# A change to a kernel

A Trainium2 kernel in raw Bass for eight cores. Each change is traced through the code before it is run; then its result is given, and at the end why.

## The inputs

From the reference program:

~~~python
D_MODEL = 1024
BATCH = 8
SEQ = 4096
DEPTH = 1
CHUNK = 64
Q_BLOCK = 128
N_MEM = 256
HEAD_DIM = 64
A_HEADS = 4
A_QK_DIM = HEAD_DIM
A_V_DIM = 2 * HEAD_DIM
B_HEADS = 8
B_DIM = HEAD_DIM
B_LEFT_CHUNKS = 8
B_BAND = B_LEFT_CHUNKS + 1
REL_CLIP = 128
C_HEADS = 4
C_DIM = 128
D_FF = 2816
ROPE_THETA = 10000.0
EPS = 1e-6
NEG = -1e30
N_BRANCH = 3
A_Q = A_HEADS * 2 * A_QK_DIM
A_V = A_HEADS * A_V_DIM
B_W = B_HEADS * B_DIM
C_W = C_HEADS * C_DIM
BRANCH_W = 512
IN_COLS = 2 * A_Q + A_V + 3 * B_W + C_W
def setup_inputs(seed: int = 0) -> dict:
    key = jax.random.key(seed)
    ks = iter(jax.random.split(key, 40))
    L, D, F = DEPTH, D_MODEL, D_FF
    def w(shape, fan_in):
        return jax.random.normal(next(ks), shape, jnp.float32) * (fan_in ** -0.5)
    def gain(shape):
        return 1.0 + 0.01 * jax.random.normal(next(ks), shape, jnp.float32)
    def small(shape, s):
        return s * jax.random.normal(next(ks), shape, jnp.float32)
    return {
        "x": jax.random.normal(next(ks), (BATCH, SEQ, D), jnp.float32),
        "mem": jax.random.normal(next(ks), (BATCH, N_MEM, D), jnp.float32),
        "ffn1_norm": gain((L, D)),
        "ffn1_wg": w((L, D, F), D),
        "ffn1_wu": w((L, D, F), D),
        "ffn1_wd": w((L, F, D), F),
        "mix_norm": gain((L, D)),
        "w_in": w((L, D, IN_COLS), D),
        "a_q_norm": gain((L, A_QK_DIM)),
        "a_k_norm": gain((L, A_QK_DIM)),
        "a_lambda": small((L, 4, A_QK_DIM), 0.1),
        "a_sub_norm": gain((L, A_V_DIM)),
        "b_q_norm": gain((L, B_DIM)),
        "b_k_norm": gain((L, B_DIM)),
        "b_rel_bias": small((L, B_HEADS, 2 * REL_CLIP + 1), 0.1),
        "mem_norm": gain((L, D)),
        "w_mem_kv": w((L, D, 2 * C_W), D),
        "c_q_norm": gain((L, C_DIM)),
        "c_k_norm": gain((L, C_DIM)),
        "w_gate": w((L, D, N_BRANCH * D), D),
        "b_gate": small((L, N_BRANCH * D), 0.01),
        "w_branch": w((L, N_BRANCH, BRANCH_W, D), BRANCH_W),
        "w_out": w((L, D, D), D),
        "ffn2_norm": gain((L, D)),
        "ffn2_wg": w((L, D, F), D),
        "ffn2_wu": w((L, D, F), D),
        "ffn2_wd": w((L, F, D), F),
        "final_norm": gain((L, D)),
    }
~~~

## The kernel

This version passes the check below. Parts that the changes do not touch are left out, as marked.

~~~python
import math
from contextlib import ExitStack
import numpy as np
import concourse.bass as bass
import concourse.mybir as mybir
from concourse.bass_utils import run_bass_kernel_spmd
F32 = mybir.dt.float32
BF16 = mybir.dt.bfloat16
AF = mybir.ActivationFunctionType
ALU = mybir.AluOpType
AX = mybir.AxisListType.X
D = 1024
SEQ = 4096
NMEM = 256
DFF = 2816
NFC = DFF // 128
T = 512
EPS = 1e-6
NSLOT = 4
SLOTW = 4096
LA = 6
LAMBDA_INIT = 0.8 - 0.6 * math.exp(-0.3 * 0)
PV_FFN1, PV_MIX, PV_FFN2, PV_FIN, PV_MEMN = 0, 8, 16, 24, 32
# ... lines 24 to 30 left out
CM_INV1024, CM_BD64, CM_C128, CM_ONES, CM_IDENT, CM_ROT, CM_MASKA, CM_ONESL, CM_ONESR, CM_SEL0, CM_SEL1 = range(11)
NCM = 11
NEG = -30000.0
SM_NEGLAM, SM_GSUB, SM_EPS, SM_ONE = 0, 1, 2, 8
CSCALE = 128.0 ** -0.5
# ... lines 36 to 60 left out
    for nm, w in units:
# ... lines 62 to 64 left out
UNITS, UOFF, WALLW = build_units()
# ... lines 66 to 97 left out
    wall = np.empty((128, WALLW), np.float32)
    for nm, w in UNITS:
# ... lines 100 to 128 left out
    cm = np.zeros((128, NCM, 128), np.float32)
# ... lines 130 to 149 left out
    pos = np.arange(S, dtype=np.float32)
# ... lines 151 to 159 left out
    bt = rel[:, idx]
    return np.ascontiguousarray(bt.transpose(1, 0, 2)).astype(np.float32)
class Dry:
    def then_inc(self, sem, value=1):
        return self
    def wait_ge(self, sem, value):
        return self
    def matmul(self, *a, **k):
        return self
    def activation(self, *a, **k):
        return self
    def copy(self, *a, **k):
        return self
    def mul(self, *a, **k):
        return self
    def tensor_tensor(self, *a, **k):
        return self
    def scalar_tensor_tensor(self, *a, **k):
        return self
# ... lines 179 to 188 left out
    def dma_start(self, *a, **k):
        return self
# ... lines 191 to 194 left out
    def wait_ge(self, name, sem, value):
        if value > self.seen.get(name, 0):
            self.seen[name] = value
            self.e.wait_ge(sem, value)
# ... lines 199 to 214 left out
    def sig(self, name, *key):
        n = self.count[name] = self.count.get(name, 0) + 1
        assert self.dry or self.value[(name, *key)] == n
        self.value[(name, *key)] = n
        return self._sem(name), 1
    def dsig(self, name, *key):
        n = self.count[name] = self.count.get(name, 0) + 16
        assert self.dry or self.value[(name, *key)] == n
        self.value[(name, *key)] = n
        return self._sem(name), 16
    def at(self, name, *key):
        return name, self._sem(name), (self.value.get((name, *key), 1) if self.dry else self.value[(name, *key)])
    def vacant(self, key, bank):
        b, n = self.need[bank]
        self.bank[key] = (bank, self.tenants[bank])
        self.tenants[bank] += 1
        self.need[bank] = (bank, self.tenants[bank])
        return f"free{b}", self._sem(f"free{b}"), n
# ... lines 233 to 237 left out
    def filled(self, key):
        return self.sig(f"full{self.bank[key][0]}", key)
    def full(self, key):
        return self.at(f"full{self.bank[key][0]}", key)
    def release(self, key):
        return self._sem(f"free{self.bank[key][0]}"), 1
    def released(self, key):
        b, n = self.bank.get(key, (0, 0))
        return f"free{b}", self._sem(f"free{b}"), n + 1
# ... lines 247 to 253 left out
    def take(self):
        b = self.banks[self.n % len(self.banks)]
        self.n += 1
        return b
JOBS = [(nm, i) for nm in ("ak", "av", "aq", "bk", "bv", "bq", "cq") for i in range(4)]
ROPED = ("ak", "aq")
TOKEN_MAJOR = ("av", "bv")
FM = [i for i, (nm, _) in enumerate(JOBS) if nm not in TOKEN_MAJOR]
RP = [i for i, (nm, _) in enumerate(JOBS) if nm in ROPED]
JOB = {j: i for i, j in enumerate(JOBS)}
JOB_CM = {"ak": CM_BD64, "aq": CM_BD64, "bk": CM_BD64, "bq": CM_BD64, "cq": CM_C128}
JOB_PV = {"ak": PV_AK, "aq": PV_AQ, "bk": PV_BK, "bq": PV_BQ, "cq": PV_CQ}
def build_program(S=SEQ, debug=False):
    NT = S // T
# ... lines 268 to 270 left out
    memT = nc.dram_tensor("memT", [D, NMEM], F32, kind="ExternalInput").ap()
    wall = nc.dram_tensor("wall", [128, WALLW], F32, kind="ExternalInput").ap()
    pvec_d = nc.dram_tensor("pvec", [128, NPV], F32, kind="ExternalInput").ap()
    cmat_d = nc.dram_tensor("cmat", [128, NCM * 128], F32, kind="ExternalInput").ap()
    cos_d = nc.dram_tensor("cosT", [128, S], F32, kind="ExternalInput").ap()
    sin_d = nc.dram_tensor("sinT", [128, S], F32, kind="ExternalInput").ap()
    btab_d = nc.dram_tensor("btab", [128, 8, 640], F32, kind="ExternalInput").ap()
    outT = nc.dram_tensor("outT", [D, S], F32, kind="ExternalOutput").ap()
    scr = nc.dram_tensor("scr", [128, WALLW], BF16, kind="Internal").ap()
# ... lines 280 to 286 left out
    x_sb = sb("x_sb", [128, 8, T], F32)
    hT = sb("hT", [128, 8, T], BF16)
    U = sb("U", [128, 24, T], BF16)
    wring = sb("wring", [128, NSLOT, SLOTW], BF16)
    cos_sb = sb("cos_sb", [128, T], F32)
    sin_sb = sb("sin_sb", [128, T], F32)
    BT = sb("BT", [128, 8, 640], BF16)
    mkT = sb("mkT", [128, 4, NMEM], BF16)
    mvc = sb("mvc", [128, 2, 4, AVW], BF16)
    cm = sb("cm", [128, NCM, 128], BF16)
# ... lines 297 to 301 left out
    ftmp = sb("ftmp", [128, 6, T], F32)
    etmp = sb("etmp", [128, 6, T], BF16)
    qn = sb("qn", [128, 2, T], BF16)
    psall = es.enter_context(nc.psum_tensor("psall", [128, 8, 512], F32))
    ps = [psall[:, i, :] for i in range(8)]
    def hid(fc):
        return U[:, fc, :]
    def C(i, m=128):
        return cm[:, i, 0:m]
# ... lines 311 to 321 left out
    ERING, BLAG = 7, 3
# ... lines 323 to 328 left out
    def a_weighted(t):
        nkb = 4 * t + 4
        plan, done = [], 0
# ... lines 332 to 343 left out
        plan[-1] += range(done, 4 * nkb)
        return plan
    Uf = U[:, 8:24, :].bitcast(F32).rearrange("p (k a) c -> p k (a c)", a=2)
    xflat = x_sb[:, :, :].rearrange("p a b -> p (a b)")
# ... lines 348 to 358 left out
    def gain(col):
        return pv[:, col:col + 1]
# ... lines 361 to 364 left out
    def job_dst(t, nm, i):
        if nm == "ak":
            return akT[:, i, t * T:(t + 1) * T]
        if nm == "aq":
            return aqT(i)
        if nm == "bk":
            return bkT[:, i, (t % 2) * T:(t % 2) * T + T]
        if nm == "bq":
            return bqT(i)
        if nm == "cq":
            return cqT(i)
        if nm == "av":
            return avc[:, t * 4 + i, :, 0:128]
        return bvc[:, (t * 4 + i) % 8, :, 0:64]
    per_tile = [f"ffn1_up{i}" for i in range(11)] + [f"ffn1_dn{dc}" for dc in range(8)]
    per_tile += ["in_ak", "in_av", "in_aq", "in_bk", "in_bv", "in_bq", "in_cq"]
    for dc in range(8):
        per_tile.append(f"gate{dc}")
        if dc % 2 == 0:
# ... lines 384 to 393 stand in the diff
    NORM_GAIN = (PV_FFN1, PV_MIX, PV_FFN2, PV_FIN)
    def b_blocks(t):
        return list(range(max(0, 4 * t - 4), 4 * t + 4))
    def b_cols(t, j):
# ... lines 398 to 400 left out
        return [(cc, j) for cc in range(4) for j in b_blocks(t)]
    def bank_of(key):
        return ps[V.bank[key][0]]
    def tick(tails):
# ... lines 405 to 418 stand in the diff
        def stat_mm(t, n, kc, square, bank=7):
            key = ("st", t, n)
            if kc == 0:
                q.wait_ge(*vacant(key, bank))
            mm = e.matmul(ps[bank][:, :], C(CM_INV1024), square, start=(kc == 0), stop=(kc == 7), skip_group_check=True)
            if kc == 7:
# ... lines 425 to 446 stand in the diff
                q.wait_ge(*vacant(key, b := nb.take()))
                q.wait_ge(*at("mksq", h))
                e.matmul(ps[b][:, 0:NMEM], C(CM_C128), sqh[:, h % 2, 0:NMEM], start=True, stop=True).then_inc(*filled(key))
            unit_end[i] = ("mk", 3)
            i = unit("mv")
            for mb in range(2):
# ... lines 453 to 459 stand in the diff
        def ffn(t, f):
            nb = Rotation(range(7))
            n_in, n_out = (0, 1) if f == 1 else (2, 3)
            for fc in range(NFC):
                if fc % 2 == 0:
                    i = unit(f"ffn{f}_up{fc // 2}")
                for part in range(2):
                    key = ("gu"[part], t, f, fc)
                    q.wait_ge(*vacant(key, b := nb.take()))
                    for kc in range(8):
                        q.wait_ge(*at("h", t, n_in, kc))
                        mm = e.matmul(ps[b][:, :], Wv(i, ((2 * (fc % 2) + part) * 8 + kc) * 128, 128), hT[:, kc, :],
                                      start=(kc == 0), stop=(kc == 7))
                    mm.then_inc(*filled(key))
                unit_end[i] = key
                if f == 1 and fc == 0 and t > 0:
                    q.wait_ge(*at("xsq", t - 1, 3, 7))
                    stat_mm(t - 1, 3, 7, U[:, 23, :])
            nb.over(range(6))
            for dc in range(8):
                i = unit(f"ffn{f}_dn{dc}")
                key = ("dn", t, f, dc)
                q.wait_ge(*vacant(key, b := nb.take()))
                for fc in range(NFC):
                    q.wait_ge(*released(("u", t, f, fc)))
                    mm = e.matmul(ps[b][:, :], Wv(i, fc * 128, 128), hid(fc), start=(fc == 0), stop=(fc == NFC - 1))
                mm.then_inc(*filled(key))
                unit_end[i] = key
                if dc >= 1:
                    q.wait_ge(*at("xsq", t, n_out, dc - 1))
                    stat_mm(t, n_out, dc - 1, U[:, 22 + (dc - 1) % 2, :])
                if f == 2 and t + 1 < NT and dc in (0, 2):
# ... lines 492 to 494 left out
            if f == 1 or t + 1 == NT:
                q.wait_ge(*at("xsq", t, n_out, 7))
                stat_mm(t, n_out, 7, U[:, 23, :])
# ... lines 498 to 503 stand in the diff
                    if ci == 0:
                        slot[nm] = unit(f"in_{nm}")
                    i = slot[nm]
                    key = ("pj", t, step)
                    q.wait_ge(*vacant(key, b := nb.take()))
                    for kc in range(8):
                        q.wait_ge(*at("h", t, 1, kc))
                        if nm in TOKEN_MAJOR:
                            mm = e.matmul(ps[b][:, :], hT[:, kc, ci * 128:(ci + 1) * 128], Wv(i, kc * 512, 512),
                                          start=(kc == 0), stop=(kc == 7))
                        else:
                            mm = e.matmul(ps[b][:, :], Wv(i, (ci * 8 + kc) * 128, 128), hT[:, kc, :],
                                          start=(kc == 0), stop=(kc == 7))
                    mm.then_inc(*filled(key))
                    unit_end[i] = key
                if step - 1 in FM:
                    key = ("hs", t, step - 1)
                    q.wait_ge(*vacant(key, b := nb.take()))
                    q.wait_ge(*at("hsq", t, step - 1))
                    e.matmul(ps[b][:, :], C(JOB_CM[JOBS[step - 1][0]]), sqh[:, FM.index(step - 1) % 2, :],
                             start=True, stop=True).then_inc(*filled(key))
                if step - 2 in RP:
                    key = ("rt", t, step - 2)
                    q.wait_ge(*vacant(key, b := nb.take()))
                    q.wait_ge(*released(("pj", t, step - 2)))
                    e.matmul(ps[b][:, :], C(CM_ROT), qn[:, RP.index(step - 2) % 2, :],
                             start=True, stop=True).then_inc(*filled(key))
        def a_tail(t, h, nb):
# ... lines 532 to 534 left out
            q.wait_ge(*vacant(key, b := nb.take()))
            q.wait_ge(*at("onorm", t, h))
            for qb in range(4):
                mm = e.matmul(ps[b][:, qb * 128:qb * 128 + 128], onorm[:, qb, :], C(CM_IDENT), start=(qb == 0),
                              stop=(qb == 3), skip_group_check=True)
            mm.then_inc(*filled(key))
            yield
        def attention_a(t, tails, nb):
# ... lines 543 to 545 left out
            def weighted(n):
# ... lines 547 to 554 left out
                for comp in range(2):
                    E = a_exp(n, comp)
                    q.wait_ge(*released(("aS", t, h, j, comp)))
                    for qb in range(qb0, 4):
                        g = 4 * comp + qb
                        mm = e.matmul(ps[g // 3][:, (g % 3) * 129:(g % 3) * 129 + 129], E[:, qb * 128:qb * 128 + 128],
# ... lines 561 to 564 left out
            for n, (h, j) in enumerate(order):
# ... lines 566 to 573 left out
                for comp in range(2):
                    rows = slice(comp * 64, comp * 64 + 64)
                    mm = e.matmul(ps[bs[comp]][:, c0:T], akT[rows, h, j * 128:(j + 1) * 128], aqT(h)[rows, c0:T],
                                  start=True, stop=not diag, skip_group_check=True)
                    if diag:
                        mm = e.matmul(ps[bs[comp]][:, c0:c0 + 128], C(CM_IDENT), C(CM_MASKA), start=False,
# ... lines 580 to 602 left out
        def attention_b(t, tails):
# ... lines 604 to 622 left out
            for n, (cc, j) in enumerate(order):
# ... lines 624 to 629 left out
                for half in range(2):
                    rows = slice(half * 64, half * 64 + 64)
                    mm = e.matmul(ps[b + half][:, 0:c1 - c0], bkT[rows, cc, (j % 8) * 128:(j % 8 + 1) * 128],
# ... lines 633 to 647 left out
        def attention_c(t, tails):
            nb = Rotation((4, 5, 6, 7))
            q.wait_ge(*at("mones"))
            q.wait_ge(*released(("mv", 1)))
            for step in range(6):
# ... lines 653 to 664 left out
                if 1 <= step < 5:
# ... lines 666 to 669 left out
                    for mb in range(2):
                        q.wait_ge(*released(("cS", t, h, mb)))
                        for qb in range(4):
                            mm = e.matmul(ps[bo + qb // 2][:, (qb % 2) * 129:(qb % 2) * 129 + 129],
# ... lines 674 to 676 left out
                if step >= 2:
                    h = step - 2
                    turn(("ctr", t, h), (h % 2) * 2, qn[:, h % 2, :], released(("cO", t, h)))
        def gates(t):
            nb = Rotation(range(7))
            for dc in range(8):
# ... lines 683 to 685 left out
                for n in range(3):
                    key = ("pg", t, dc, n)
                    q.wait_ge(*vacant(key, b := nb.take()))
                    for kc in range(8):
                        mm = e.matmul(ps[b][:, :], Wv(i, (n * 8 + kc) * 128, 128), hT[:, kc, :],
                                      start=(kc == 0), stop=(kc == 7))
                    mm.then_inc(*filled(key))
                unit_end[i] = key
                for n in range(3):
                    key = ("pb", t, dc, n)
                    q.wait_ge(*vacant(key, b := nb.take()))
                    for kc in range(4):
                        if n == 0:
                            q.wait_ge(*released(("otr", t, kc)))
                        else:
                            q.wait_ge(*released((("btr", "ctr")[n - 1], t, kc)))
                        mm = e.matmul(ps[b][:, :], Wv(ib, (((dc % 2) * 3 + n) * 4 + kc) * 128, 128), oT(n, kc),
                                      start=(kc == 0), stop=(kc == 3))
                    mm.then_inc(*filled(key))
                unit_end[ib] = key
            for dc in range(8):
# ... lines 707 to 709 left out
                q.wait_ge(*vacant(key, b := nb.take()))
                for kc in range(8):
                    q.wait_ge(*at("y", t, kc))
                    mm = e.matmul(ps[b][:, :], Wv(i, ((dc % 4) * 8 + kc) * 128, 128), yT(kc),
                                  start=(kc == 0), stop=(kc == 7))
                mm.then_inc(*filled(key))
                unit_end[i] = key
                if dc >= 1:
                    q.wait_ge(*at("xsq", t, 2, dc - 1))
# ... lines 719 to 725 stand in the diff
                    q.wait_ge(*at("x0sq" + "ad"[kc % 2], t, kc))
# ... lines 727 to 732 stand in the diff
            attention_c(t, tails)
            gates(t)
            ffn(t, 2)
    def act_program(e):
        q = Waits(e)
# ... lines 738 to 761 stand in the diff
                e.activation(out=sqh[:, h % 2, 0:NMEM], in_=bank_of(key)[:, 0:NMEM], func=AF.Square,
                             scale=1.0).then_inc(*sig("mksq", h))
                q.wait_ge(*full(("mkst", h)))
                if h >= 2:
                    q.wait_ge(*released(("mk", h - 2)))
                rstd(ftmp[:, h % 2, 0:NMEM], bank_of(("mkst", h))[:, 0:NMEM], ("mkst", h), "mkr", h)
            for mb in range(2):
                q.wait_ge(*full(("mv", mb)))
                e.copy(out=mvc[:, mb, :, 0:128],
                       in_=bank_of(("mv", mb))[:, :].rearrange("p (a c) -> p a c", c=128)).then_inc(*release(("mv", mb)))
        def x_square(t, n, dc, key):
            q.wait_ge(*released(key))
            if dc >= 2:
                q.wait_ge(*at("statmm", t, n, dc - 2))
            e.activation(out=U[:, 22 + dc % 2, :], in_=x_sb[:, dc, :], func=AF.Square,
                         scale=1.0).then_inc(*sig("xsq", t, n, dc))
        def norm(t, n):
            key = ("st", t, n)
            q.wait_ge(*full(key))
            if n == 0 and t > 0:
                q.wait_ge(*at("h", t - 1, 2, 7))
            elif n == 3 and t + 1 < NT:
                q.wait_ge(*at("h", t + 1, 0, 7))
            elif n == 1 and t > 0:
                q.wait_ge(*at("h", t - 1, 3, 7))
            elif n > 0:
                q.wait_ge(*at("h", t, n - 1, 7))
            rstd(rn, bank_of(key)[:, :], key, "r", t, n)
        def next_square(t, kc):
# ... lines 791 to 793 left out
            e.activation(out=xnext_sq(kc), in_=xnext(kc), func=AF.Square, scale=1.0).then_inc(*sig("nsq", t, kc))
        def ffn(t, f):
            for fc in range(NFC):
                sg = ftmp[:, fc % 3, :]
                if fc >= 3:
                    q.wait_ge(*released(("u", t, f, fc - 3)))
                elif f == 1 and t > 0:
# ... lines 801 to 803 left out
                q.wait_ge(*full(("g", t, f, fc)))
                e.activation(out=sg, in_=bank_of(("g", t, f, fc))[:, :], func=AF.Exp,
                             scale=-1.0).then_inc(*sig("sig1", t, f, fc))
                q.wait_ge(*at("sig1", t, f, fc))
                e.activation(out=sg, in_=sg, func=AF.Ln, bias=one_ap, scale=1.0).then_inc(*sig("sig2", t, f, fc))
                q.wait_ge(*at("sig2", t, f, fc))
                e.activation(out=sg, in_=sg, func=AF.Exp, scale=-1.0).then_inc(*sig("sig3", t, f, fc))
            n = 1 if f == 1 else 3
            if f == 2 and t + 1 < NT:
                for kc in range(4):
                    next_square(t + 1, kc)
            for dc in range(8):
                x_square(t, n, dc, ("dn", t, f, dc))
                if f == 2 and t + 1 < NT:
                    if dc == 1:
                        for kc in range(4, 8):
                            next_square(t + 1, kc)
                    if dc == 2:
                        norm(t + 1, 0)
            if f == 1 or t + 1 == NT:
# ... lines 824 to 832 stand in the diff
                               in_=bank_of(key)[:, :].rearrange("p (a c) -> p a c", c=128)).then_inc(*release(key))
                    elif nm == "bv":
                        e.copy(out=job_dst(t, nm, ci),
                               in_=bank_of(key)[:, :].rearrange("p (a c) -> p a c", c=64)).then_inc(*release(key))
                    else:
                        m = FM.index(step)
                        if m >= 2:
                            q.wait_ge(*full(("hs", t, FM[m - 2])))
                        e.activation(out=sqh[:, m % 2, :], in_=bank_of(key)[:, :], func=AF.Square,
                                     scale=1.0).then_inc(*sig("hsq", t, step))
                if step - 1 in FM:
                    m = FM.index(step - 1)
                    q.wait_ge(*full(("hs", t, step - 1)))
                    if m >= 2:
                        q.wait_ge(*released(("pj", t, FM[m - 2])))
                    rstd(ftmp[:, m % 2, :], bank_of(("hs", t, step - 1))[:, :], ("hs", t, step - 1), "hr", t, step - 1)
        def a_tail(t, h):
# ... lines 850 to 852 left out
            e.activation(out=asm[:, 12:16], in_=asm[:, 8:12], func=AF.Ln, bias=eps_ap,
                         scale=1.0 / 128).then_inc(*sig("oln", t, h))
            q.wait_ge(*at("oln", t, h))
            e.activation(out=asm[:, 12:16], in_=asm[:, 12:16], func=AF.Exp, scale=-0.5).then_inc(*sig("or", t, h))
            yield
        def attention_a(t, tails):
            nkb = 4 * t + 4
            for h in range(4):
                for j in range(nkb):
                    c0 = max(j - 4 * t, 0) * 128
                    if h * nkb + j >= ERING:
                        ph, pj = divmod(h * nkb + j - ERING, nkb)
                        q.wait_ge(*at("apv", t, ph, pj))
                    for comp in range(2):
                        key = ("aS", t, h, j, comp)
                        q.wait_ge(*full(key))
                        e.activation(out=a_exp(h * nkb + j, comp)[:, c0:T], in_=bank_of(key)[:, c0:T],
                                     func=AF.Exp, scale=0.125).then_inc(*release(key))
# ... lines 871 to 876 left out
        def attention_b(t, tails):
            order = b_order(t)
            for n, (cc, j) in enumerate(order):
# ... lines 880 to 883 left out
                q.wait_ge(*full(("bS", t, cc, j)))
                b = V.bank[key][0]
                e.activation(out=b_exp(n)[:, :, 0:c1 - c0], in_=psall[:, b:b + 2, 0:c1 - c0], func=AF.Exp,
                             scale=0.125).then_inc(*release(key))
                tick(tails)
                tick(tails)
                if cc == 0 and j == order[-1][1]:
                    while tails:
                        tick(tails)
        def attention_c(t):
            for h in range(4):
                for mb in range(2):
                    key = ("cS", t, h, mb)
                    if h == 3:
                        q.wait_ge(*at("cpv", t, 0, mb))
                    q.wait_ge(*full(key))
                    e.activation(out=etmp[:, (2 * h + mb) % 6, :], in_=bank_of(key)[:, :], func=AF.Exp,
                                 scale=CSCALE).then_inc(*release(key))
        def gates(t):
            for dc in range(8):
                for n in range(3):
                    key = ("pg", t, dc, n)
                    gf = ftmp[:, n, :]
                    q.wait_ge(*full(key))
                    e.activation(out=gf, in_=bank_of(key)[:, :], func=AF.Exp, bias=smb[:, dc * 3 + n:dc * 3 + n + 1],
                                 scale=-1.0).then_inc(*release(key))
                    q.wait_ge(*released(key))
                    e.activation(out=gf, in_=gf, func=AF.Ln, bias=one_ap, scale=1.0).then_inc(*sig("gate2", t, dc, n))
                    if dc >= 2:
                        q.wait_ge(*at("y", t, dc - 2))
                    q.wait_ge(*at("gate2", t, dc, n))
                    e.activation(out=etmp[:, (dc * 3 + n) % 6, :], in_=gf, func=AF.Exp,
                                 scale=-1.0).then_inc(*sig("gate3", t, dc, n))
            for dc in range(8):
# ... lines 918 to 924 stand in the diff
                    q.wait_ge(*at(f"xl{kc // 4}", t))
                    e.activation(out=U[:, kc, :], in_=x_sb[:, kc, :], func=AF.Square,
# ... lines 927 to 933 stand in the diff
            attention_c(t)
            gates(t)
            ffn(t, 2)
    def dve_program(e):
        q = Waits(e)
        def setup():
            e.memset(eps_ap, EPS).then_inc(*sig("eps"))
            e.memset(one_ap, 1.0).then_inc(*sig("ones"))
# ... lines 942 to 954 left out
                                op=ALU.mult).then_inc(*sig("lammul", g))
            for g in range(2):
                q.wait_ge(*at("lammul", g))
                e.reduce_sum(out=sm[:, 4 + g:5 + g], in_=lamt[:, 64 * g:64 * g + 64], axis=AX).then_inc(*sig("lamsum", g))
# ... lines 959 to 972 stand in the diff
                                       in1=ftmp[:, h % 2, 0:NMEM], op0=ALU.mult,
# ... lines 974 to 982 stand in the diff
                src = xnext(kc) if n == 0 and t > 0 else x_sb[:, kc, :]
                e.scalar_tensor_tensor(out=dst, in0=src, scalar=gain(NORM_GAIN[n] + kc), in1=rn,
                                       op0=ALU.mult, op1=ALU.mult).then_inc(*sig("h", t, n, kc))
        def ffn(t, f):
            for fc in range(NFC):
# ... lines 988 to 991 left out
                q.wait_ge(*full(ku))
                q.wait_ge(*released(kg))
# ... lines 994 to 998 left out
            for dc in range(8):
                key = ("dn", t, f, dc)
                q.wait_ge(*full(key))
                if f == 1 and t > 0:
                    q.wait_ge(*at(f"xl{dc // 4}", t))
                e.scalar_tensor_tensor(out=x_sb[:, dc, :], in0=bank_of(key)[:, :], scalar=0.5, in1=x_sb[:, dc, :],
                                       op0=ALU.mult, op1=ALU.add).then_inc(*release(key))
                if f == 2 and t + 1 < NT and 3 <= dc <= 5:
                    norm(t + 1, 0, range(8)[3 * dc - 9:3 * dc - 6])
            if f == 1 or t + 1 == NT:
# ... lines 1009 to 1014 stand in the diff
                    key = ("pj", t, step - 1)
                    dst = job_dst(t, nm, ci)
                    if nm in ROPED:
                        k = RP.index(step - 1)
                        dst = qn[:, k % 2, :]
                        if k >= 2:
                            q.wait_ge(*full(("rt", t, RP[k - 2])))
                            q.wait_ge(*at("t1", t, RP[k - 2]))
                    q.wait_ge(*at("hr", t, step - 1))
                    e.scalar_tensor_tensor(out=dst, in0=bank_of(key)[:, :], scalar=gain(JOB_PV[nm]),
                                           in1=ftmp[:, m % 2, :], op0=ALU.mult, op1=ALU.mult).then_inc(*release(key))
                if step - 2 in RP:
                    i = step - 2
                    nm, ci = JOBS[i]
                    t1, t2 = ftmp[:, 2 + RP.index(i) % 2, :], ftmp[:, 4, :]
                    key = ("rt", t, i)
                    q.wait_ge(*at("sin", t))
                    q.wait_ge(*full(key))
                    if RP.index(i) >= 1:
                        q.wait_ge(*at("rope", t, RP[RP.index(i) - 1]))
                    e.tensor_tensor(out=t2, in0=bank_of(key)[:, :], in1=sin_sb[:, :], op=ALU.mult).then_inc(*release(key))
                    q.wait_ge(*at("t1", t, i))
                    q.wait_ge(*released(key))
                    e.tensor_tensor(out=job_dst(t, nm, ci), in0=t1, in1=t2, op=ALU.add).then_inc(*sig("rope", t, i))
        def a_tail(t, h):
# ... lines 1040 to 1042 left out
            e.tensor_copy(out=oraw[:, 6:8, :].rearrange("p b c -> p (b c)"),
                          in_=ps[2][:, 0:258]).then_inc(*release(("ao", t, h, 1)))
            for x in range(2):
                q.wait_ge(*released(("ao", t, h, x)))
# ... lines 1047 to 1069 left out
            for qb in range(4):
                if qb == 2 and h == 3:
                    yield
                mm = e.scalar_tensor_tensor(out=onorm[:, qb, :], in0=odiff[:, qb, :], scalar=asm[:, 12 + qb:13 + qb],
# ... lines 1074 to 1114 left out
        def attention_b(t, tails):
            order = b_order(t)
            q.wait_ge(*at("btexp"))
            for n, (cc, j) in enumerate(order):
                qlo, qhi, c0, c1 = b_cols(t, j)
                E = b_exp(n)[:, :, 0:c1 - c0]
# ... lines 1121 to 1131 left out
        def attention_c(t, tails):
            while tails:
                tick(tails)
            for step in range(6):
                if 1 <= step < 5:
# ... lines 1137 to 1144 left out
                    q.wait_ge(*full(("ctr", t, h - 2) if h >= 2 else ("btr", t, 2 + h)))
# ... lines 1146 to 1148 left out
                if step >= 2:
                    key = ("ctr", t, step - 2)
                    q.wait_ge(*full(key))
                    e.tensor_copy(out=oT(2, step - 2), in_=bank_of(key)[:, :]).then_inc(*release(key))
        def gates(t):
            fa, fb = ftmp[:, 3, :], ftmp[:, 4, :]
            for dc in range(8):
                for n in range(3):
                    key = ("pb", t, dc, n)
                    q.wait_ge(*at("gate3", t, dc, n))
                    q.wait_ge(*full(key))
# ... lines 1160 to 1165 left out
                    if n == 1:
                        q.wait_ge(*released(("pb", t, dc, 0)))
                        q.wait_ge(*released(key))
                        e.tensor_tensor(out=fa, in0=fa, in1=fb, op=ALU.add).then_inc(*sig("ysum", t, dc))
                q.wait_ge(*released(key))
                e.tensor_tensor(out=yT(dc), in0=fa, in1=fb, op=ALU.add).then_inc(*sig("y", t, dc))
            for dc in range(8):
                key = ("po", t, dc)
                q.wait_ge(*full(key))
                e.tensor_tensor(out=x_sb[:, dc, :], in0=bank_of(key)[:, :], in1=x_sb[:, dc, :],
# ... lines 1176 to 1182 stand in the diff
                    q.wait_ge(*at(f"xl{kc // 4}", t))
                    e.tensor_tensor(out=U[:, kc, :], in0=x_sb[:, kc, :], in1=x_sb[:, kc, :],
                                    op=ALU.mult).then_inc(*sig("x0sqd", t, kc))
# ... lines 1186 to 1191 stand in the diff
            attention_c(t, tails)
            gates(t)
# ... lines 1194 to 1214 stand in the diff
                    q.wait_ge(*at("y", t - 1, 7))
                q.wait_ge(*at("cos", t))
# ... lines 1217 to 1245 stand in the diff
            e.dma_start(out=sin_sb[:, :], in_=sin_d[:, t * T:(t + 1) * T]).then_inc(*dsig("sin", t))
        def next_x(t, kcs):
            for kc in kcs:
                e.dma_start(out=xnext(kc), in_=xsrc[:, kc, t * T:(t + 1) * T]).then_inc(*dsig(f"xn{kc}", t))
        def store(t, hf):
# ... lines 1251 to 1275 stand in the diff
            q.wait_ge(*at(f"st{hf}", NT - 1))
    dry = Dry()
    for program in (pe_program, act_program, dve_program, pool_program, sp_program):
        program(dry)
# ... lines 1280 to 1301 left out
def make_core_inputs(inputs, b, S=SEQ, shared=None):
    x = np.asarray(inputs["x"])
    mem = np.asarray(inputs["mem"])
    d = dict(shared)
    d["xT"] = np.ascontiguousarray(x[b, :S].T)
    d["memT"] = np.ascontiguousarray(mem[b].T)
    return d
def make_shared(inputs, S=SEQ):
    inp = {k: np.asarray(v, dtype=np.float32) for k, v in inputs.items() if k not in ("x", "mem")}
    cmat, cosT, sinT = build_consts(S)
    return {
        "wall": build_wall(inp),
# ... lines 1314 to 1319 left out
def kernel(**inputs):
    x = np.asarray(inputs["x"])
    B, S, _ = x.shape
# ... lines 1323 to 1330 left out
~~~

## The check

Each version is built for the chip and then run in the instruction-level simulator with its race detector on. The run must end, and the outputs must be finite and agree with the reference within bounds. A version can fail by a data race, a semaphore race, a deadlock, NaN or inf, wrong values, a read of memory that it has not written, or a refusal by the build. The simulator fills memory that was never written with NaN and refuses most reads of bytes that still belong to an earlier tile.

## Change 1, to the kernel above

~~~diff
--- before.py
+++ after.py
@@ -384,10 +384,30 @@
             per_tile.append(f"br{dc // 2}")
     per_tile += ["wo0", "wo1"]
     per_tile += [f"ffn2_up{i}" for i in range(11)] + [f"ffn2_dn{dc}" for dc in range(8)]
-    stream = ["mk", "mv"] + per_tile * NT
-    PT = len(per_tile)
     UIDX = {nm: k for k, (nm, w) in enumerate(UNITS)}
+    UOFF["mem"] = (0, 2 * 8 * NMEM)
+    stream = []
+    for t in range(NT):
+        for nm in per_tile:
+            if t == 0 and nm == "in_ak":
+                stream.append((t, "mem"))
+            stream.append((t, nm))
+            if t == 0 and nm == "in_cq":
+                stream += [(t, "mk"), (t, "mv")]
+    place = {u: i for i, u in enumerate(stream)}
     unit_end = {}
+    def home(nm):
+        return UIDX[nm] % 3
+    def is_cast(i):
+        t, nm = stream[i]
+        return nm != "mem" and (nm in ("mk", "mv") or t <= home(nm))
+    def is_kept(i):
+        t, nm = stream[i]
+        return nm not in ("mem", "mk", "mv") and t == home(nm) and t + 1 < NT
+    i_mem = place[0, "mem"]
+    memx = wring[:, i_mem % NSLOT, :].bitcast(F32).rearrange("p (k s) -> p k s", k=8)
+    memh = U[:, 16:20, :].rearrange("p a (b s) -> p (a b) s", b=2)
+    memsq = U[:, 20:24, :].rearrange("p a (b s) -> p (a b) s", b=2)
     V = Values()
     sig, dsig, at = V.sig, V.dsig, V.at
     vacant, beside, filled, full, release, released = V.vacant, V.beside, V.filled, V.full, V.release, V.released
@@ -405,14 +425,22 @@
         for g in list(tails):
             if next(g, "end") == "end":
                 tails.remove(g)
+    def landed(i):
+        return at(("cast" if is_cast(i) else "w") + str(i % NSLOT), i)
+    def slot_waits(q, i):
+        k = i - NSLOT
+        if k >= 0:
+            q.wait_ge(*(at("mh", 7) if k == i_mem else full(unit_end[k])))
+            if is_kept(k):
+                q.wait_ge(*at(f"kept{k % NSLOT}", k))
     def pe_program(e):
         q = Waits(e)
         pos = [0]
         def unit(name):
             i = pos[0]
-            assert stream[i] == name, (stream[i], name)
+            assert stream[i][1] == name, (stream[i], name)
             pos[0] += 1
-            q.wait_ge(*at(f"w{i % NSLOT}", i))
+            q.wait_ge(*landed(i))
             return i
         def Wv(i, off, n):
             return wring[:, i % NSLOT, off:off + n]
@@ -425,22 +453,23 @@
                 mm.then_inc(*filled(key))
             else:
                 mm.then_inc(*sig("statmm", t, n, kc))
+        def memory_norm(b):
+            key = ("ms",)
+            pos[0] += 1
+            q.wait_ge(*vacant(key, b))
+            for kc in range(8):
+                q.wait_ge(*at("msq", kc // 4))
+                mm = e.matmul(ps[b][:, 0:NMEM], C(CM_INV1024), memsq[:, kc, :], start=(kc == 0), stop=(kc == 7))
+            mm.then_inc(*filled(key))
         def memory():
             nb = Rotation(range(8))
-            q.wait_ge(*at("cm"))
-            key = ("ms",)
-            q.wait_ge(*vacant(key, b := nb.take()))
-            for kc in range(8):
-                q.wait_ge(*at("msq", kc // 4))
-                mm = e.matmul(ps[b][:, 0:NMEM], C(CM_INV1024), U[:, kc, 0:NMEM], start=(kc == 0), stop=(kc == 7))
-            mm.then_inc(*filled(key))
             i = unit("mk")
             for h in range(4):
                 key = ("mk", h)
                 q.wait_ge(*vacant(key, b := nb.take()))
                 for kc in range(8):
                     q.wait_ge(*at("mh", kc))
-                    mm = e.matmul(ps[b][:, 0:NMEM], Wv(i, (h * 8 + kc) * 128, 128), hT[:, kc, 0:NMEM],
+                    mm = e.matmul(ps[b][:, 0:NMEM], Wv(i, (h * 8 + kc) * 128, 128), memh[:, kc, :],
                                   start=(kc == 0), stop=(kc == 7))
                 mm.then_inc(*filled(key))
                 key = ("mkst", h)
@@ -453,7 +482,7 @@
                 key = ("mv", mb)
                 q.wait_ge(*vacant(key, b := nb.take()))
                 for kc in range(8):
-                    mm = e.matmul(ps[b][:, :], hT[:, kc, mb * 128:(mb + 1) * 128], Wv(i, kc * 512, 512),
+                    mm = e.matmul(ps[b][:, :], memh[:, kc, mb * 128:(mb + 1) * 128], Wv(i, kc * 512, 512),
                                   start=(kc == 0), stop=(kc == 7))
                 mm.then_inc(*filled(key))
             unit_end[i] = ("mv", 1)
@@ -498,6 +527,8 @@
         def projections(t):
             nb = Rotation(range(8))
             slot = {}
+            if t == 0:
+                memory_norm(nb.take())
             for step in range(len(JOBS) + 2):
                 if step < len(JOBS):
                     nm, ci = JOBS[step]
@@ -719,7 +750,7 @@
                     stat_mm(t, 2, dc - 1, U[:, 22 + (dc - 1) % 2, :])
             q.wait_ge(*at("xsq", t, 2, 7))
             stat_mm(t, 2, 7, U[:, 23, :])
-        memory()
+        q.wait_ge(*at("cm"))
         for t in range(NT):
             if t == 0:
                 for kc in range(8):
@@ -727,6 +758,8 @@
                     stat_mm(t, 0, kc, U[:, kc, :])
             ffn(t, 1)
             projections(t)
+            if t == 0:
+                memory()
             tails, nb = [], Rotation((3, 4, 5, 6, 7))
             attention_a(t, tails, nb)
             attention_b(t, tails)
@@ -738,24 +771,19 @@
         def setup():
             q.wait_ge(*at("lamsum", 1))
             e.activation(out=sm[:, 6:8], in_=sm[:, 4:6], func=AF.Exp).then_inc(*sig("lamexp"))
-            for hh in range(2):
-                q.wait_ge(*at("bt", hh))
-                stg = xflat[:, 0:2560].rearrange("p (h c) -> p h c", h=4)
-                e.mul(out=BT[:, hh * 4:(hh + 1) * 4, :], in_=stg, mul=8.0).then_inc(*sig("btcopy", hh))
-            q.wait_ge(*at("btmask", 1))
-            e.activation(out=BT[:, :, :], in_=BT[:, :, :], func=AF.Exp, scale=0.125).then_inc(*sig("btexp"))
         def rstd(out, p, key, name, *event):
             e.activation(out=out, in_=p, func=AF.Ln, bias=eps_ap, scale=1.0).then_inc(*release(key))
             q.wait_ge(*released(key))
             e.activation(out=out, in_=out, func=AF.Exp, scale=-0.5).then_inc(*sig(name, *event))
-        def memory():
-            q.wait_ge(*at("memx"))
-            for g in range(2):
-                e.activation(out=U[:, 4 * g:4 * g + 4, 0:NMEM], in_=x_sb[:, 4 * g:4 * g + 4, 0:NMEM],
-                             func=AF.Square, scale=1.0).then_inc(*sig("msq", g))
-            q.wait_ge(*at("ones"))
+        def memory_norm():
             q.wait_ge(*full(("ms",)))
             rstd(rn[:, 0:NMEM], bank_of(("ms",))[:, 0:NMEM], ("ms",), "mr")
+        def memory_square():
+            q.wait_ge(*landed(i_mem))
+            for g in range(2):
+                e.activation(out=memsq[:, 4 * g:4 * g + 4, :], in_=memx[:, 4 * g:4 * g + 4, :],
+                             func=AF.Square, scale=1.0).then_inc(*sig("msq", g))
+        def memory():
             for h in range(4):
                 key = ("mk", h)
                 q.wait_ge(*full(key))
@@ -824,9 +852,17 @@
                 norm(t, n)
         def projections(t):
             for step in range(len(JOBS) + 1):
+                if t == 0 and step == 1:
+                    memory_norm()
                 if step < len(JOBS):
                     nm, ci = JOBS[step]
                     key = ("pj", t, step)
+                    if t == 0 and nm in TOKEN_MAJOR:
+                        hb = 4 * TOKEN_MAJOR.index(nm) + ci
+                        q.wait_ge(*at("btmask", 1))
+                        bexp = e.activation(out=BT[:, hb, :], in_=BT[:, hb, :], func=AF.Exp, scale=1.0)
+                        if hb == 7:
+                            bexp.then_inc(*sig("btexp"))
                     q.wait_ge(*full(key))
                     if nm == "av":
                         e.copy(out=job_dst(t, nm, ci),
@@ -918,7 +954,6 @@
                 x_square(t, 2, dc, ("po", t, dc))
             norm(t, 2)
         setup()
-        memory()
         for t in range(NT):
             if t == 0:
                 for kc in range(0, 8, 2):
@@ -927,7 +962,11 @@
                                  scale=1.0).then_inc(*sig("x0sqa", t, kc))
                 norm(t, 0)
             ffn(t, 1)
+            if t == 0:
+                memory_square()
             projections(t)
+            if t == 0:
+                memory()
             tails = []
             attention_a(t, tails)
             attention_b(t, tails)
@@ -959,14 +998,16 @@
             q.wait_ge(*at("lamexp"))
             e.scalar_tensor_tensor(out=sm[:, SM_NEGLAM:SM_NEGLAM + 1], in0=sm[:, 7:8], scalar=-LAMBDA_INIT,
                                    in1=sm[:, 6:7], op0=ALU.add, op1=ALU.subtract).then_inc(*sig("neglam"))
-            q.wait_ge(*at("btcopy", 1))
+        def mask_bias():
+            q.wait_ge(*at("bt"))
             e.memset(BT[64:128, :, 0:64], NEG).then_inc(*sig("btmask", 0))
             e.memset(BT[0:64, :, 4 * 128 + 64:4 * 128 + 128], NEG).then_inc(*sig("btmask", 1))
-        def memory():
+        def memory_norm():
             q.wait_ge(*at("mr"))
             for kc in range(8):
-                e.scalar_tensor_tensor(out=hT[:, kc, 0:NMEM], in0=x_sb[:, kc, 0:NMEM], scalar=gain(PV_MEMN + kc),
+                e.scalar_tensor_tensor(out=memh[:, kc, :], in0=memx[:, kc, :], scalar=gain(PV_MEMN + kc),
                                        in1=rn[:, 0:NMEM], op0=ALU.mult, op1=ALU.mult).then_inc(*sig("mh", kc))
+        def memory():
             for h in range(4):
                 q.wait_ge(*at("mkr", h))
                 e.scalar_tensor_tensor(out=mkT[:, h, :], in0=bank_of(("mk", h))[:, 0:NMEM], scalar=gain(PV_CK),
@@ -974,9 +1015,7 @@
                                        op1=ALU.mult).then_inc(*release(("mk", h)))
         def norm(t, n, kcs=range(8)):
             q.wait_ge(*at("r", t, n))
-            if n == 0 and t == 0:
-                q.wait_ge(*full(("mv", 1)))
-            elif n == 0:
+            if n == 0 and t > 0:
                 q.wait_ge(*full(("u", t - 1, 2, NFC - 1)))
             for kc in kcs:
                 dst = hT[:, kc, :] if n < 3 else Uf[:, kc, :]
@@ -1009,6 +1048,10 @@
                 norm(t, 1 if f == 1 else 3)
         def projections(t):
             for step in range(len(JOBS) + 2):
+                if t == 0 and step == 2:
+                    mask_bias()
+                if t == 0 and step == 5:
+                    memory_norm()
                 if step - 1 in FM:
                     nm, ci = JOBS[step - 1]
                     m = FM.index(step - 1)
@@ -1176,7 +1219,6 @@
                                 op=ALU.add).then_inc(*release(key))
             norm(t, 2)
         setup()
-        memory()
         for t in range(NT):
             if t == 0:
                 for kc in range(1, 8, 2):
@@ -1186,6 +1228,8 @@
                 norm(t, 0)
             ffn(t, 1)
             projections(t)
+            if t == 0:
+                memory()
             tails = []
             attention_a(t, tails)
             attention_b(t, tails)
@@ -1194,21 +1238,15 @@
             ffn(t, 2)
     def pool_program(e):
         q = Waits(e)
-        done = [0]
-        def cast_to(k):
-            while done[0] <= min(k, len(UNITS) - 1):
-                i = done[0]
-                o, w = UOFF[UNITS[i][0]]
-                if i >= LA:
-                    q.wait_ge(*at(f"w{(i - LA) % NSLOT}", i - LA))
-                e.dma_start(out=scr[:, o:o + w], in_=wall[:, o:o + w]).then_inc(*dsig(f"cast{i % LA}", i))
-                done[0] += 1
-        e.dma_start(out=cm[:, :, :], in_=cmat_d.rearrange("p (a b) -> p a b", a=NCM)).then_inc(*dsig("cm"))
-        cast_to(LA - 1)
-        for t in range(NT):
-            for k, i in enumerate(RP):
-                if t == 0:
-                    cast_to(UIDX[f"in_{JOBS[i][0]}"] + 2 + LA)
+        def load(i):
+            if is_cast(i):
+                slot_waits(q, i)
+                o, w = UOFF[stream[i][1]]
+                e.dma_start(out=wring[:, i % NSLOT, 0:w], in_=wall[:, o:o + w]).then_inc(*dsig(f"cast{i % NSLOT}", i))
+        def rope(t, nm):
+            for i in range(4):
+                i = JOB[nm, i]
+                k = RP.index(i)
                 if k >= 2:
                     q.wait_ge(*at("rope", t, RP[k - 2]))
                 elif t > 0:
@@ -1217,29 +1255,33 @@
                 q.wait_ge(*released(("pj", t, i)))
                 e.tensor_tensor(out=ftmp[:, 2 + k % 2, :], in0=qn[:, k % 2, :], in1=cos_sb[:, :],
                                 op=ALU.mult).then_inc(*sig("t1", t, i))
-            if t == 0:
-                cast_to(len(UNITS) - 1)
+        e.dma_start(out=cm[:, :, :], in_=cmat_d.rearrange("p (a b) -> p a b", a=NCM)).then_inc(*dsig("cm"))
+        for i, (t, nm) in enumerate(stream):
+            if i == 1:
+                q.wait_ge(*at("xl0", 0))
+                q.wait_ge(*at("xl1", 0))
+            k = i - NSLOT
+            if k >= 0 and stream[k][1] == "mem" or t > 0 and stream[k][1] == "in_ak":
+                rope(stream[k][0], "ak")
+            elif stream[k][1] == "in_aq":
+                rope(stream[k][0], "aq")
+            load(i)
+            if (t, nm) == (0, "mem"):
+                e.dma_start(out=BT[:, :, :], in_=btab_d).then_inc(*dsig("bt"))
     def sp_program(e):
         q = Waits(e)
         e.dma_start(out=pv[:, :], in_=pvec_d[:, 0:PV_LAM]).then_inc(*dsig("pv"))
         e.dma_start(out=lamv, in_=pvec_d[:, PV_LAM:NPV]).then_inc(*dsig("lam"))
-        for hh in range(2):
-            if hh == 1:
-                q.wait_ge(*at("btcopy", 0))
-            stg = xflat[:, 0:2560].rearrange("p (h c) -> p h c", h=4)
-            e.dma_start(out=stg, in_=btab_d[:, hh * 4:(hh + 1) * 4, :]).then_inc(*dsig("bt", hh))
-        q.wait_ge(*at("btcopy", 1))
-        e.dma_start(out=x_sb[:, :, 0:NMEM], in_=memT.rearrange("(k p) s -> p k s", p=128)).then_inc(*dsig("memx"))
         xsrc = xT.rearrange("(k p) s -> p k s", p=128)
         def tile_data(t):
             for hf in range(2):
-                if t == 0:
-                    q.wait_ge(*at("mh", 4 * hf + 3))
-                    q.wait_ge(*at("msq", hf))
-                else:
+                if t > 0:
                     store(t - 1, hf)
                 e.dma_start(out=x_sb[:, 4 * hf:4 * hf + 4, :],
                             in_=xsrc[:, 4 * hf:4 * hf + 4, t * T:(t + 1) * T]).then_inc(*dsig(f"xl{hf}", t))
+            if t > 0:
+                rotations(t)
+        def rotations(t):
             if t > 0:
                 q.wait_ge(*at("rope", t - 1, RP[-1]))
             e.dma_start(out=cos_sb[:, :], in_=cos_d[:, t * T:(t + 1) * T]).then_inc(*dsig("cos", t))
@@ -1251,25 +1293,38 @@
             q.wait_ge(*at("h", t, 3, 4 * hf + 3))
             e.dma_start(out=outT.rearrange("(k p) s -> p k s", p=128)[:, 4 * hf:4 * hf + 4, t * T:(t + 1) * T],
                         in_=Uf[:, 4 * hf:4 * hf + 4, :]).then_inc(*dsig(f"st{hf}", t))
-        for i, nm in enumerate(stream):
-            t, p = divmod(i - 2, PT)
-            if i == 4:
-                tile_data(0)
-            elif t > 0 and p == 5:
-                tile_data(t)
-            if t >= 0 and t + 1 < NT:
-                if p == per_tile.index("ffn2_up3"):
+        def load(i):
+            t, nm = stream[i]
+            o, w = UOFF[nm]
+            slot_waits(q, i)
+            if nm == "mem":
+                e.dma_start(out=memx, in_=memT.rearrange("(k p) s -> p k s", p=128)).then_inc(*dsig(f"w{i % NSLOT}", i))
+            else:
+                k = place[home(nm), nm]
+                q.wait_ge(*at(f"kept{k % NSLOT}", k))
+                e.dma_start(out=wring[:, i % NSLOT, 0:w], in_=scr[:, o:o + w]).then_inc(*dsig(f"w{i % NSLOT}", i))
+        def keep(i):
+            if i >= 0 and is_kept(i):
+                o, w = UOFF[stream[i][1]]
+                q.wait_ge(*landed(i))
+                e.dma_start(out=scr[:, o:o + w], in_=wring[:, i % NSLOT, 0:w]).then_inc(*dsig(f"kept{i % NSLOT}", i))
+        tile_data(0)
+        for i, (t, nm) in enumerate(stream):
+            if i - place[t, per_tile[0]] == 5:
+                if t == 0:
+                    rotations(0)
+                else:
+                    tile_data(t)
+            if t + 1 < NT:
+                if nm == "ffn2_up3":
                     q.wait_ge(*at("y", t, 7))
                     next_x(t + 1, range(5))
-                elif p == per_tile.index("ffn2_dn4"):
+                elif nm == "ffn2_dn4":
                     q.wait_ge(*released(("u", t, 2, NFC - 1)))
                     next_x(t + 1, range(5, 8))
-            o, w = UOFF[nm]
-            if i < len(UNITS):
-                q.wait_ge(*at(f"cast{i % LA}", i))
-            if i >= NSLOT:
-                q.wait_ge(*full(unit_end[i - NSLOT]))
-            e.dma_start(out=wring[:, i % NSLOT, 0:w], in_=scr[:, o:o + w]).then_inc(*dsig(f"w{i % NSLOT}", i))
+            if not is_cast(i):
+                load(i)
+            keep(i - 2)
         for hf in range(2):
             store(NT - 1, hf)
         for hf in range(2):
~~~

### Trace

1. Hunks in order.
- Stream: "mem" enters before tile 0's in_ak, mk and mv after in_cq; `home`, `is_cast`, `is_kept`; `memx` aliases a wring slot, `memh` U[16:20], `memsq` U[20:24].
- `landed`, `slot_waits`: semaphores cast0-3, w0-3, kept0-3.
- PE: `memory_norm` (key ms) opens projections(0); `memory()` follows them; "cm" wait moved.
- ACT: staging copy of BT gone, Exp per head in the av/bv steps; `memory_norm` at step 1, `memory_square` after ffn(0,1), `memory` after projections.
- DVE: `mask_bias` at step 2, `memory_norm` at step 5, `memory` after projections; wait on mv 1 removed from norm(0,0).
- Pool: casts wall straight into wring, ropes interleaved, BT load. SP: loads from scr, keeps to scr, mem load.

2. Shapes. per_tile opens with 11 + 8 units, so mem is 19, in_ak 20, in_av 21, in_aq 22, in_bk 23, in_cq 26, mk 27, mv 28. memx is slot 3: 4096 bf16 = 2048 fp32 = 8 x 256. memh and memsq are 4 x 512 = 8 x 256 bf16. BT is loaded fp32 to bf16 from Pool; the Trainium skill says a casting DMA must come from GpSimd, so that and the wall casts are legal.

3. Can the slot ring lose data? Load 23 reuses slot 3: `at("mh", 7) if k == i_mem`. mh 7 follows mr, which follows full ms, which follows both msq, so ACT's and DVE's reads of memx are done. For other units `full(unit_end[k])` covers PE's reads and `kept` covers SP's copy out. keep(i-4) is issued at SP trip i-2, before any load of i. Within one slot, each semaphore's successive DMAs are separated by the previous unit's consumption. A scr read occurs only when t > home, so home + 1 < NT and the keep exists. Closed.

4. Does Pool deadlock at i = 23? `rope(0, "ak")` precedes load 23. It needs pj 0-3 released (DVE steps 1-4) and rope 0 and 1 (DVE steps 2 and 3). The PE side uses only units 20-22, already issued. DVE's mh comes at the start of step 5, needing mr from ACT step 1. `mask_bias` needs bt, issued at i = 19. For negative k, `stream[k]` is a late ffn2_dn unit and matches nothing. No cycle.

5. Is U free for memsq and memh? ACT's norm(0,1) waited `full(("st",0,1))`, posted by PE after every dn matmul and stat matmul; the Trainium skill states that matmuls complete in program order. DVE's memh write is after r(0,1) as well. Where aqT, bqT, cqT and oT lie is in lines left out, so overlap with 16..23 cannot be settled from here.

6. Is rn overwritten while DVE norm(0,1) still reads it? ACT's `memory_norm()` runs at step 1, after `q.wait_ge(*full(key))` for pj 0 in step 0. PE filled pj 0 only after `at("h", t, 1, kc)` for all kc. The reads are finished; that position of the call closes it.

7. BT: ACT waits btmask 1, posted by the second of two in-order DVE memsets, which follow the "bt" wait. exp(1.0·b) equals the old exp(0.125·8b); -30000 gives 0. btexp is posted with head 7 and attention_b waits for it. Norm(0,0) no longer needs mv 1, as hT has no earlier reader.

8. `memory()` now runs straight after projections and uses shared scratch. sqh first: the hs matmuls that read it precede mk 0 on PE, and ACT waited full of each hs. That one holds.

9. ftmp next. ACT memory writes `rstd(ftmp[:, h % 2, 0:NMEM], ...)`, and its release wait is only `if h >= 2: ... released(("mk", h - 2))`. In the old order these were early uses of ftmp; now the projections have just used it. FM has 20 entries; FM[17..19] = 25, 26, 27. Job 26 has m = 18 and job 27 m = 19. DVE reads `in1=ftmp[:, m % 2, :]`: ftmp[0] for pj 26, ftmp[1] for pj 27. What has ACT waited for by then? Its last projection wait is, for m = 19, `released(("pj", t, FM[m - 2]))`, that is pj 25. pj 26 and pj 27 are not waited for in ACT's own code.

10. Could PE carry the order through a bank? Takes in projections(0): ms 1, pj 28, hs 20, rt 8, total 57. The last eight are hs 23 in bank 1, pj 25 in 2, hs 24 in 3, pj 26 in 4, hs 25 in 5, pj 27 in 6, hs 26 in 7, hs 27 in 0. `memory()` begins a new Rotation: mk 0 takes bank 0 (waits hs 27, released by ACT), mkst 0 bank 1 (hs 23, ACT), mk 1 bank 2 (pj 25), mkst 1 bank 3 (hs 24). pj 26's bank 4 is first wanted by mk 2 and pj 27's bank 6 by mk 3. So before h = 0's write to ftmp[0] nothing in PE depends on pj 26's release, nor before h = 1's write to ftmp[1] on pj 27's.

11. Other routes: PE's mk matmuls wait mh (DVE step 5, early). Unit 27's cast waits in_bk's last fill; the aq ropes before it need at most pj 11's release. mksq is ACT's own. None reaches DVE steps 27 or 28. The ACT write of ftmp[0, 0:256] and the DVE read of ftmp[0] for pj 26 are therefore unordered; likewise ftmp[1] and pj 27. For h = 2 and 3, mk 0 and mk 1 releases by DVE come after those reads, so only the first two are exposed.

12. Remaining: DVE `memory` takes mkr and its PSUM bank, ordered by that chain; rotations(0) at SP trip 5 supplies cos and sin before the ropes; the mem load in slot 3 waits full of ffn1_dn4.

13. Weighing: the build, the ring and the early tile 0 work show no earlier failure. The ftmp overlap is missing an ordering on every schedule, though in time DVE would usually read first, so values would likely be right; a race detector should report it at the start of ACT's memory(). The forecast is a data race on ftmp[0] between ACT's Ln for mkst 0 and DVE's normalisation of cq's third job. The unseen U layout is a smaller doubt.

Verdict before the run: it fails with a data race (chance of passing: 7 in 100).

### Result

The version failed with a data race.

~~~text
RaceCondition: Single-core race (core 0)
WRITE(ftmp) without proper synchronization with prior op READ(ftmp) which is DVE instruction #129, but this WRITE is only synchronized with DVE instructions through #128.
Prior Instruction I-36327 : DVE TensorScalarPtr out=[dt.bfloat16@U_set+5120:[[12288, 128], [1, 512]]] in=[dt.float32@psall_set+2048:[[4096, 128], [1, 512]], dt.float32@pv_set+69:[[200, 128], [1, 1]], dt.float32@ftmp_set:[[3072, 128], [1, 512]]] op0=AluOpType.mult reverse0=False op1=AluOpType.mult reverse1=False apply_transpose=False is_tensor_scalar_addr=False is_scalar_tensor_tensor=True is_tensor_tensor_scan=False negate_second_output=False  update:S[s_free4]++1
Current Instruction I-26935 : ACT Activation out=[dt.float32@ftmp_set:[[3072, 128], [1, 256]]] in=[dt.float32@psall_set+512:[[4096, 128], [1, 256]], dt.float32@sm_set+2:[[16, 128], [1, 1]], 1, 0] func=ActivationFunctionType.Ln  update:S[s_free1]++1
~~~

## Trying a fix

Steps 9 to 11 of the trace found this fault. The READ is DVE #129, `in1=ftmp[:, m % 2, :]` for job 26, which releases `free4`; the WRITE is ACT's Ln in `memory()` for `mkst` 0, which releases `free1`. ACT is synchronized only through DVE #128. The same gap covers job 27 and `mkst` 1.

~~~diff
--- before.py
+++ after.py
@@ -793,4 +793,6 @@
                 if h >= 2:
                     q.wait_ge(*released(("mk", h - 2)))
+                else:
+                    q.wait_ge(*released(("pj", 0, FM[h - 2])))
                 rstd(ftmp[:, h % 2, 0:NMEM], bank_of(("mkst", h))[:, 0:NMEM], ("mkst", h), "mkr", h)
             for mb in range(2):
~~~

`FM[h - 2]` is job 26 for h = 0 and job 27 for h = 1, so each scratch half is rewritten only after its DVE reader. Both releases need only ACT's finished `hr` work, so no cycle arises. Banks 4 and 6 are next released by DVE for `mk` 2 and `mk` 3, after the counted increments. The remaining doubt is a later overlap in `U` or the exponent ring, whose layout is in left-out lines; that weighs moderately. Chance of passing: 85 in 100.

The patched version passed the check.

The run confirms that the patched version passes the check; it was not run on a chip. The patch cures the fault: both skipped trips now wait for the DVE reads of `ftmp[0]` and `ftmp[1]`. It gives up the overlap of ACT's first two `rstd` calls in `memory()` with those reads. A single wait on pj 27 before the loop would also do, with more order. The h = 1 half was not tested alone.

## Why change 1 failed

The deciding rule is in the Trainium skill's overview page: engines run in parallel, ordered only by semaphores, and unsynchronised access to one memory is a real hazard. Before the change, ACT's `memory()` ran ahead of tile 0, so no projection read of ftmp preceded it and the guard `if h >= 2` was enough. A chip could give pj 26 wrong factors; not run.

The trace in hindsight. The trace's forecast was right, and steps 9 to 11 decided it. Step 5 rested in part on left-out lines; the pass of the patched version shows no fault from an overlap in U in the simulator. The second exposed pair of step 11, ftmp[1] with pj 27, is closed by the h = 1 wait, though no run showed it failing by itself. That pass also bears out steps 3 and 4 in the simulator: neither the slot ring nor Pool's ropes failed the check.

To carry over. When a block is moved behind another that shares its scratch, check the first trips whose guard is skipped (`if h >= 2`): each must be ordered after the last reads and writes of that scratch by the block now in front of it. A wait of its own does that, and so does a chain of waits already there, as with `sqh` in step 8.
